# A change to a kernel

A Trainium2 kernel in raw Bass. Each change is traced through the code before it is run; then its result is given, and at the end why.

## The inputs

From the reference program:

~~~python
D_MODEL = 1024
BATCH = 1
SEQ = 256
DEPTH = 1
D_MIX = D_MODEL
ATTN_HEADS = 8
ATTN_HD = 64
ATTN_W = ATTN_HEADS * ATTN_HD
MOBA_BLOCK = 256
MOBA_TOPK = 3
Q_BLOCK = 128
REC_HEADS = 4
REC_DK = 128
REC_DV = 128
REC_W = REC_HEADS * REC_DK
REC_VW = REC_HEADS * REC_DV
REC_CHUNK = 64
PEER_HEADS = 8
PEER_NKEYS = 128
PEER_N = PEER_NKEYS * PEER_NKEYS
PEER_DKEY = 256
PEER_TOPK = 16
PEER_TOKEN_BLOCK = 128
NORM_EPS = 1e-6
IN_WIDTHS = [ATTN_W, ATTN_W, ATTN_W, REC_W, REC_W, REC_VW, REC_VW]
IN_COLS = sum(IN_WIDTHS)
IN_SPLITS = [int(c) for c in np.cumsum(IN_WIDTHS)[:-1]]
DEPTH_2 = 2
CHUNK = 64
HEAD_DIM = 64
CONV_WIDTH = D_MODEL // 2
LRU_WIDTH = D_MODEL // 2
CONV_GROUPS = CONV_WIDTH // HEAD_DIM
LRU_HEADS = LRU_WIDTH // HEAD_DIM
SHORT_CONV_K = 3
LRU_CONV_K = 4
RG_C = 8.0
SB_HEADS = D_MODEL // HEAD_DIM
D_FF = ((8 * D_MODEL // 3 + 255) // 256) * 256
N_MOD = 6
EPS = 1e-6
_drawn_inputs = setup_inputs
def setup_inputs(seed=0):
    out = dict(first_inputs(seed))
    for name, value in second_inputs(seed + 1).items():
        if name != "x":
            out[name + "_2"] = value
    return out
def setup_inputs(seed=0):
    import zlib
    import numpy as np
    out = dict(_drawn_inputs(seed))
    spreads = {}
    factors = {'norm2_g': 4.53,
     'l0_mix_norm_2': 5.714,
     'l0_conv_b_b_2': 64.0,
     'l0_rg_a_b_2': 200.0,
     'l0_rg_x_b_2': 200.0,
     'l0_ffn_norm_2': 43.364,
     'l1_mix_norm_2': 200.0,
     'l1_q_norm_2': 200.0,
     'l1_k_norm_2': 200.0,
     'l1_ffn_norm_2': 53.483}
    for name, (base, spread) in spreads.items():
        noise = np.random.default_rng([zlib.crc32(name.encode()), seed]).standard_normal(out[name].shape)
        drawn = base * np.exp(spread * noise) if base else spread * noise
        out[name] = __import__('jax').numpy.asarray(drawn.astype(out[name].dtype))
    for name, factor in factors.items():
        out[name] = (out[name] * factor).astype(out[name].dtype)
    return out
~~~

## The kernel

This version passes the check below. Parts that the changes do not touch are left out, as marked.

~~~python
from contextlib import ExitStack
import numpy as np
import concourse.bass as bass
from concourse import mybir
F32 = mybir.dt.float32
F32R = mybir.dt.float32r
I32 = mybir.dt.int32
U32 = mybir.dt.uint32
ALU = mybir.AluOpType
ACT = mybir.ActivationFunctionType
AX = mybir.AxisListType
P = 128
D = 1024
T = 256
KT = D // P
# ... lines 16 to 20 left out
FF = 2816
FU = FF // P
LH, LW = 4, 512
# ... lines 24 to 43 stand in the diff
COL = {}
_at = 0
for _name, _n in COLS:
# ... lines 47 to 52 left out
def build(nc, xT, cols_d, w_d, alibi_d, masks_d, ident_d, tri_d, blk_d, sbmask_d, iota_d, subk_d, rg_d,
          u_d, v_d, out):
    with ExitStack() as ctx:
        def sb(name, shape, dt=F32):
            return ctx.enter_context(nc.sbuf_tensor(name, shape, dt))
        def sem(name):
            return ctx.enter_context(nc.semaphore(name))
        psum = ctx.enter_context(nc.psum_tensor("psum", [P, 8 * 512], F32))
        bank = [psum[:, 512 * i:512 * i + 512] for i in range(8)]
# ... lines 62 to 68 stand in the diff
        lnv = sb("lnv", [P, T])
        cols = sb("cols", [P, NCOLS])
        ones = sb("ones", [P, P])
        ident = sb("ident", [P, P])
        mcol = sb("mcol", [P, 96])
        gain = sb("gain", [P, 4, 8])
# ... lines 75 to 81 stand in the diff
        def place(base, items, on=arena):
            at, arena = base, on
            for name, shape, *dt in items:
                n = int(np.prod(shape))
                v = arena[:, at:at + n]
                if dt:
                    v = v.bitcast(dt[0])
                if len(shape) == 2:
                    v = v.rearrange("p (a b) -> p a b", b=shape[1])
                elif len(shape) == 3:
                    v = v.rearrange("p (a b c) -> p a b c", b=shape[1], c=shape[2])
                S[name] = v
                at += n
            assert at <= on.shape[1], (at, items[0][0])
            return at
        place(0, [("qf", (4, 256)), ("fT", (4, 256)), ("lf", (4, 256)), ("kk", (4, 256)), ("cum", (4, 256)),
                  ("D0", (4, 256)), ("D1", (4, 256)), ("K0", (4, 256)), ("K1", (4, 256)),
                  ("Q0", (4, 256)), ("Q1", (4, 256)), ("irow", (2, 512)), ("grow", (2, 512)),
                  ("qa", (4, 256)), ("ka", (4, 256)), ("va", (2, 512)), ("STd", (4, 2, 128)), ("ST01", (4, 128)),
# ... lines 101 to 115 stand in the diff
        second = sb("second", [P, 12544])
        for n, shape in [(f"{n}{i}", [P, 256]) for i in (0, 1) for n in ("fh", "fl")] + \
                        [("yh", [P, KT, T]), ("yl", [P, KT, T]), ("xl", [P, KT, T])] + \
                        [(f"{n}{i}", [P, 2048]) for i in (0, 1) for n in ("whi", "wlo")] + \
                        [(f"{n}{i}", [P, 1024]) for i in (0, 1) for n in ("dhi", "dlo")]:
            tensor = sb(n, shape)
            S[n] = tensor[:, :, :] if len(shape) == 3 else tensor[:, :]
        xl = S["xl"]
        place(0, [("rxp", (4, 259)), ("gg", (4, 256)), ("ac", (4, 256)), ("prod", (4, 258)), ("xr", (4, 256)),
# ... lines 125 to 134 left out
        def r32(ap):
            return ap.bitcast(F32R)
        def col(name, i=0, n=1):
            return cols[:, COL[name][0] + i:COL[name][0] + i + n]
        x_in = sem("x_in")
        const_in = sem("const_in")
        peer_in = sem("peer_in")
        late_in = sem("late_in")
        landed = [sem(f"landed{i}") for i in range(RING)]
        unit_done = sem("unit_done")
        unit_out = [sem(f"unit_out{i}") for i in range(2)]
        ffn_used = sem("ffn_used")
        ffn_silu = sem("ffn_silu")
        bank_full = sem("bank_full")
        norm_sq, norm_sum, norm_rs, norm_out = (sem(n) for n in (
            "norm_sq", "norm_sum", "norm_rs", "norm_out"))
        h_new = sem("h_new")
        dve_seq, act_seq, pool_seq = sem("dve_seq"), sem("act_seq"), sem("pool_seq")
        hg_f, hg_lf, hg_kk, hg_cum, hg_d, hg_e, hg_kq, hg_ps, hg_st = (sem(n) for n in (
            "hg_f", "hg_lf", "hg_kk", "hg_cum", "hg_d", "hg_e", "hg_kq", "hg_ps", "hg_st"))
        rec_o, rec_ss, rec_var, rec_rs, rec_row, rec_t, rec_cat = (sem(n) for n in (
            "rec_o", "rec_ss", "rec_var", "rec_rs", "rec_row", "rec_t", "rec_cat"))
        at_s, at_l, at_mx, at_p, at_pn, at_t, at_pt, at_o, at_cat = (sem(n) for n in (
            "at_s", "at_l", "at_mx", "at_p", "at_pn", "at_t", "at_pt", "at_o", "at_cat"))
        hn_t, sc_ps, sc_in, idx_ready, sc_sub, gate_e, act_gelu, wts_ready, acc_ready, po_t = (
            sem(n) for n in ("hn_t", "sc_ps", "sc_in", "idx_ready", "sc_sub", "gate_e",
# ... lines 161 to 168 stand in the diff
        cat0_full, cat0_hi, z_lo = sem("cat0_full"), sem("cat0_hi"), sem("z_lo")
        w_hi, w_lo, d_hi, d_lo, x_hi, x_lo, f_full, f_hi, f_lo = (sem(n) for n in (
            "w_hi", "w_lo", "d_hi", "d_lo", "x_hi", "x_lo", "f_full", "f_hi", "f_lo"))
        qk_sq, qk_sum, qk_ln, qk_rs, qk_ready, z_ps, z_ln, z_sp, z_ls, z_lk, z_af, z_arg, z_w, z_wm, z_o, z_out = (sem(n) for n in (
            "qk_sq", "qk_sum", "qk_ln", "qk_rs", "qk_ready", "z_ps", "z_ln", "z_sp", "z_ls", "z_lk", "z_af", "z_arg", "z_w", "z_wm",
            "z_o", "z_out"))
        stored = sem("stored")
        class Order:
            def __init__(self, eng, s):
                self.eng, self.s, self.n = eng, s, 0
            def mark(self, ins):
                ins.then_inc(self.s, 1)
                self.n += 1
                return self.n
            def wait(self, n=None):
                self.eng.wait_ge(self.s, self.n if n is None else n)
        H_MIX, H_PEER, H_F, H_L0, H_FFN0, H_L1, H_FINAL = 4, 8, 16, 24, 32, 40, 48
        def wait_unit_out(eng, g, it=0):
            for name, base, per in (("outproj", 0, 1), ("l0out", H_F, 2), ("l1out", H_FFN0, 2)):
                if UNIT0[name] <= g < UNIT0[name] + UNITS[name]:
                    eng.wait_ge(h_new, base + per * (g - UNIT0[name] + 1))
                    return
            for f in (0, 1):
                j = g - UNIT0[f"ffn{f}"]
                if 0 <= j < FU:
                    eng.wait_ge(f_full, it * 4 + (FU * f + j + 1))
                    return
            joined = sum(1 for n in ("outproj", "l0out", "ffn0", "l1out") for j in range(UNITS[n])
                         if UNIT0[n] + j <= g and (UNIT0[n] + j) % 2 == g % 2)
            eng.wait_ge(unit_out[g % 2], it * 2 + (g // 2 + 1 - joined))
        def down_done(f, j):
            return (FU - 1) * f + j + 1
        def looped(eng, lo, hi, body):
            n = (hi - lo) // 4
            with eng.Fori(0, n) as it:
                for u in range(4):
                    body(it * 4 + (lo + u), lo + u, it)
            for j in range(lo + 4 * n, hi):
                body(j, j, 0)
        PO_BANK = [6, 7, 1, 2]
        def flat(ap):
            return ap.rearrange("p a b -> p (a b)")
        block = ctx.enter_context(nc.Block())
# ... lines 212 to 218 stand in the diff
                    return
                if b >= SPLIT0:
                    for f, k in (("ffn0", 0), ("ffn1", 1)):
                        if UNIT0[f] <= b < UNIT0[f] + FU:
                            sp.wait_ge(d_lo, it * 4 + (b - UNIT0[f] + 1 + FU * k))
# ... lines 224 to 241 stand in the diff
                    load(0, g0 + j, w_d[name][j])
                def body(j, u, it):
                    wait_slot(g0 + u, it)
                    load(0, g0 + u, w_d[name][j])
                if n > 4:
                    looped(sp, 4, n, body)
            sp.wait_ge(h_new, H_FINAL)
            sp.dma_start(out, hT[:, :, :]).then_inc(stored, 16)
            sp.wait_ge(stored, 16)
        @block.gpsimd
        def _(pool):
            seq = Order(pool, pool_seq)
            g = nc.gpsimd
            g.memset(ones[:, :], 1.0).then_inc(x_in, 16)
# ... lines 256 to 260 left out
            seq.wait()
            pool.wait_ge(hg_f, 4)
            g.tensor_scalar(flat(S["kk"]), flat(S["fT"]), -1.0, 1.0, ALU.mult, ALU.add).then_inc(hg_kk, 1)
            pool.wait_ge(hg_kk, 1)
            for i, b in enumerate(LEVELS):
# ... lines 266 to 276 left out
                g.tensor_tensor(kd[:, :, 0, :], kk[:, :, 0, :], E[:, :, 0, :], ALU.mult).then_inc(hg_kq, 1)
                g.tensor_tensor(qd[:, :, 1, :], qf[:, :, 1, :], E[:, :, 1, :], ALU.mult).then_inc(hg_kq, 1)
            pool.wait_ge(h_new, H_MIX)
            g.dma_start(S["subk"], subk_d).then_inc(peer_in, 16)
            g.dma_start(S["iota"], iota_d).then_inc(peer_in, 16)
            for ph in range(4):
# ... lines 283 to 287 left out
                for k in range(SLOTS):
                    n = ph * SLOTS + k
                    if n >= GRING and n % 2 == 0:
                        pool.wait_ge(rows_used, n - GRING + 2)
                    g.indirect_dma_start(S["rows"][:, n % GRING, :], None, table,
                                         bass.IndirectOffsetOnAxis(S["idx"][:, tt, k:k + 1], 0)
                                         ).then_inc(row_in[n % GRING], 16)
            pool.wait_ge(h_new, H_F)
# ... lines 296 to 299 left out
            g.tensor_tensor(flat(S["ix"]), flat(S["iT"]), flat(S["xr"]), ALU.mult).then_inc(lru_ix, 1)
# ... lines 301 to 305 left out
            for h in range(SBH):
# ... lines 307 to 309 left out
                g.tensor_tensor(w, w, m, ALU.mult).then_inc(z_wm, 1)
        @block.scalar
        def _(act):
# ... lines 313 to 316 left out
            def norm(n, need_h, xn_free=None, shift=None):
                if n not in (0, 3):
                    load_log_exp()
                if need_h and shift is None:
                    act.wait_ge(h_new, need_h)
                for k in range(KT):
                    if shift is not None:
                        act.wait_ge(h_new, need_h - KT + k + 1)
                    a.activation(sq[:, k, :], hT[:, k, :], ACT.Square).then_inc(norm_sq, 1)
                act.wait_ge(norm_sum, n + 1)
                seq.mark(a.activation(lnv[:, :], NORM[:, 0:T], ACT.Ln, scale=1.0 / D, bias=col("eps")))
                seq.wait()
                a.activation(rstd[:, :], lnv[:, :], ACT.Exp, scale=-0.5).then_inc(norm_rs, 1)
                if shift is not None:
                    for k in range(KT):
                        act.wait_ge(norm_out, 8 * (n - 1) + k + 1)
                        if k == 0:
                            act.wait_ge(unit_done, xn_free)
                        a.activation(r32(xh[:, k, :]), sq[:, k, :], ACT.Identity, bias=shift[:, k:k + 1]
                                     ).then_inc(x_hi, 1)
            def split(g, it=0):
# ... lines 338 to 349 stand in the diff
            load_log_exp()
            act.wait_ge(x_in, 48)
            norm(0, 0)
            a.activation(silc[:, :], col("c", 0, 8), ACT.Silu).then_inc(silc_ready, 1)
# ... lines 354 to 357 left out
            act.wait_ge(lam_a, 1)
            a.activation(small[:, 8:12], small[:, 4:8], ACT.Sigmoid).then_inc(lam_b, 1)
# ... lines 360 to 373 left out
            def at_copy(i):
# ... lines 375 to 377 left out
                a.activation(flat(S[f"PT{i % 2}"]), bank[5][:, :], ACT.Copy).then_inc(at_pt, 1)
# ... lines 379 to 401 left out
            seq.mark(a.activation(S["osm"][:, 40:48], S["osm"][:, 32:40], ACT.Ln, scale=1.0 / P, bias=col("eps")))
            seq.wait()
            a.activation(S["osm"][:, 48:56], S["osm"][:, 40:48], ACT.Exp, scale=-0.5).then_inc(rec_rs, 1)
            for tt in range(TT):
                act.wait_ge(rec_t, tt + 1)
                for h in range(RH):
                    a.activation(S["cat"][:, 4 + h, tt * P:(tt + 1) * P], bank[4 + tt][:, h * P:(h + 1) * P],
                                 ACT.Copy, scale=col("recg", h)).then_inc(rec_cat, 1)
# ... lines 410 to 429 stand in the diff
            act.wait_ge(lam_a, 2)
            seq.mark(a.activation(small[:, 24:28], small[:, 20:24], ACT.Exp, scale=-1.0))
            seq.wait()
            a.activation(small[:, 28:32], small[:, 24:28], ACT.Ln, bias=col("one")).then_inc(lam_b, 1)
            for tt in range(TT):
                act.wait_ge(rows_used, SLOTS * (2 * tt + 1))
                if tt:
                    act.wait_ge(wts_ready, 1)
                a.activation(S["gel"], S["act"][:, tt, :], ACT.Gelu).then_inc(act_gelu, 1)
# ... lines 439 to 445 stand in the diff
                act.wait_ge(unit_done, G0 + j + 1)
                a.activation(S["rxp"][:, 2 * j:2 * j + 2, 3:259],
                             bank[(G0 + j) % 2][:, :].rearrange("p (a t) -> p a t", a=2), ACT.Copy
                             ).then_inc(unit_out[(G0 + j) % 2], 1)
# ... lines 450 to 456 left out
            for b in range(8):
                act.wait_ge(rg_ps, b // 2 + 1)
                dst = S["rT"] if b < 4 else S["iT"]
                a.activation(dst[:, b % 4, :], bank[2 + b // 2][:, 256 * (b % 2):256 * (b % 2) + 256], ACT.Sigmoid,
                             bias=col("ba" if b < 4 else "bx", b % 4)).then_inc(rg_sig, 1)
# ... lines 462 to 473 left out
            a.activation(flat(S["l2"]), flat(S["tT"]), ACT.Ln, bias=col("one")).then_inc(lru_l, 1)
# ... lines 475 to 491 left out
            def silu(f):
                G0 = UNIT0[f"ffn{f}"]
                n0 = FU * f
                def hidden(j, u, it):
                    act.wait_ge(unit_done, it * 4 + (G0 + u + 1))
# ... lines 497 to 502 left out
                    a.activation(r32(S[f"fh{u % 2}"]), S[f"fa{u % 2}"], ACT.Copy).then_inc(f_hi, 1)
# ... lines 504 to 541 left out
            def z_first(h):
# ... lines 543 to 545 left out
                seq.wait()
                seq.mark(a.activation(S[f"ez{b}"], S[f"az{b}"], ACT.Exp, scale=-1.0))
                seq.wait()
                if h >= 2:
                    act.wait_ge(z_sp, h - 1)
                a.activation(S[f"lz{b}"], S[f"ez{b}"], ACT.Ln, bias=col("one")).then_inc(z_ln, 1)
# ... lines 552 to 556 left out
            def z_copy(pr):
                act.wait_ge(z_o, 2 * pr + 2)
                a.activation(r32(S["oTh"][:, pr, :]), bank[6 + pr % 2][:, 0:256], ACT.Copy).then_inc(z_out, 1)
# ... lines 560 to 573 left out
        def _(dve):
            v = nc.vector
            seq = Order(dve, dve_seq)
            def norm(n, gains, dst):
                dve.wait_ge(norm_rs, n + 1)
                for k in range(KT):
                    ins = v.scalar_tensor_tensor(dst[:, k, :], hT[:, k, :], gains[:, k:k + 1], rstd[:, :],
                                                 ALU.mult, ALU.mult)
                    ins.then_inc(h_new if dst is hT else norm_out, 1)
            def norm_split(n, gains, shift):
                dve.wait_ge(norm_sum, n + 1)
                norm(n, gains, sq)
                for k in range(KT):
                    dve.wait_ge(x_hi, 8 * (n - 3) + k + 1)
                    v.scalar_tensor_tensor(r32(xl[:, k, :]), sq[:, k, :], shift[:, k:k + 1], xh[:, k, :],
# ... lines 589 to 601 stand in the diff
            dve.wait_ge(x_in, 48)
            v.tensor_tensor(small[:, 4:8], col("lb", 0, 4), col("lb", 4, 4), ALU.subtract).then_inc(lam_a, 1)
            v.tensor_scalar(small[:, 16:20], col("lam", 0, 4), -1.0, None, ALU.mult).then_inc(dve_seq, 1)
            seq.n += 1
# ... lines 606 to 611 stand in the diff
            wait_unit_out(dve, 2)
            wait_unit_out(dve, 3)
            for h in range(RH):
                v.tensor_scalar(S["fT"][:, h, :], S["fT"][:, h, :], small[:, 12 + h:13 + h], small[:, 8 + h:9 + h],
                                ALU.mult, ALU.add).then_inc(hg_f, 1)
            seq.mark(v.memset(flat(S["D1"]), 1.0))
            seq.wait()
# ... lines 619 to 645 left out
            def at_logits(i):
# ... lines 647 to 650 left out
                v.tensor_tensor(S[f"L{b}"], bank[4][:, :], S["alibi"][:, i, :], ALU.add).then_inc(at_l, 1)
# ... lines 652 to 657 left out
                seq.wait()
                v.tensor_scalar(m, m, -1.0, None, ALU.mult).then_inc(at_mx, 1)
            def at_norm(i):
# ... lines 661 to 666 left out
                seq.wait()
                for h in range(nh):
                    p = S[f"P{b}"][:, h * w:(h + 1) * w]
                    v.tensor_scalar(p, p, s[:, h:h + 1], None, ALU.mult).then_inc(at_pn, 1)
# ... lines 671 to 682 left out
            for u in range(4, 14):
                if u in (6, 7):
                    read_unit(u, flat(S["ka"][:, 2 * (u - 6):2 * (u - 6) + 2, :]))
                if u in (8, 9, 10, 11):
                    c = u % 2
                    dst = S["va"] if u < 10 else S["irow"]
                    dve.wait_ge(unit_done, u + 1)
                    v.tensor_copy(dst[:, :, 256 * c:256 * c + 256],
                                  bank[u % 2][:, :].rearrange("p (a n) -> p a n", a=2)).then_inc(unit_out[u % 2], 1)
                if 0 <= u - 12 < 6:
                    at_store(u - 12)
# ... lines 694 to 699 stand in the diff
                    dve.wait_ge(hg_ps, 9)
                    dve.wait_ge(hg_st, 15)
                    for c in range(2):
                        o = S["STd"][:, 2 * c:2 * c + 2, :, :].rearrange("p a b t -> p (a b) t")
# ... lines 704 to 716 stand in the diff
            dve.wait_ge(rec_rs, 1)
            wait_unit_out(dve, 12)
            wait_unit_out(dve, 13)
            for tt in range(TT):
                o = S[f"orow{tt}"]
                r = S["osm"][:, 48 + 4 * tt:52 + 4 * tt].unsqueeze(2).broadcast_to([P, RH, P])
                seq.mark(v.tensor_tensor(o, bank[2 + tt][:, :].rearrange("p (h e) -> p h e", h=RH), r, ALU.mult))
                seq.wait()
# ... lines 725 to 734 stand in the diff
                seq.mark(last)
                seq.wait()
                for i in range(n):
# ... lines 738 to 740 left out
                seq.wait()
# ... lines 742 to 744 left out
                seq.wait()
# ... lines 746 to 749 left out
            for tt in range(TT):
# ... lines 751 to 753 left out
                seq.wait()
# ... lines 755 to 759 left out
                seq.wait()
                seq.mark(top16(S["cand"], S["cand2"], S["sc"], S["pos"], PH))
                seq.wait()
                seq.mark(v.tensor_scalar(S["posa"], flat(S["pos"]), 4, None, ALU.logical_shift_right))
                seq.mark(v.tensor_scalar(S["posb"], flat(S["pos"]), 15, None, ALU.bitwise_and))
                seq.wait()
                seq.mark(v.tensor_copy(S["fa"], S["posa"]))
                seq.mark(v.tensor_copy(S["fb"], S["posb"]))
                seq.wait()
                f4 = S["if16"].rearrange("p (h c) i -> p h c i", c=2)
                oh = S["oh"]
                for c, (f, e) in enumerate(((S["fa"], S["e1"]), (S["fb"], S["e2"]))):
                    seq.mark(v.tensor_tensor(oh, f.unsqueeze(2).broadcast_to([P, SLOTS, 16]),
                                             S["iota"].unsqueeze(1).broadcast_to([P, SLOTS, 16]), ALU.is_equal))
                    seq.wait()
# ... lines 775 to 777 left out
                    seq.wait()
                    seq.mark(v.tensor_reduce(e, oh, AX.X, ALU.add))
                    seq.wait()
                seq.mark(v.scalar_tensor_tensor(S["e1"], S["e1"], float(NK), S["e2"], ALU.mult, ALU.add))
                seq.wait()
                v.tensor_copy(S["idx"][:, tt, :], S["e1"]).then_inc(idx_ready, 1)
# ... lines 784 to 787 left out
            for ph in range(4):
                tt = ph // 2
                for k in range(SLOTS):
                    n = ph * SLOTS + k
                    row = S["rows"][:, n % GRING, :]
                    dve.wait_ge(row_in[n % GRING], 16 * (n // GRING + 1))
# ... lines 794 to 798 left out
                    if k < 2:
                        v.tensor_scalar(vacc[k], row, w, None, ALU.mult).then_inc(rows_used, 1)
# ... lines 801 to 804 left out
                if ph % 2 == 0:
# ... lines 806 to 808 left out
                    seq.mark(v.tensor_reduce(t8, g3, AX.X, ALU.add))
                    seq.wait()
                    seq.mark(v.reciprocal(t8, t8))
                    seq.wait()
                    seq.mark(v.tensor_tensor(g3, g3, t8.unsqueeze(2).broadcast_to([P, PH, 16]), ALU.mult))
                    seq.wait()
                    dve.wait_ge(act_gelu, tt + 1)
# ... lines 816 to 828 stand in the diff
                    seq.wait()
                    v.tensor_tensor(S["acc"][:, tt, :], vacc[1], S["acc"][:, tt, :], ALU.add).then_inc(acc_ready, 1)
                    dve.wait_ge(acc_ready, tt + 1)
            dve.wait_ge(lam_b, 2)
            seq.mark(v.scalar_tensor_tensor(small[:, 40:44], small[:, 16:20], 0.0, small[:, 28:32], ALU.max, ALU.add))
            seq.wait()
            seq.mark(v.tensor_scalar(small[:, 32:36], small[:, 40:44], 8.0, None, ALU.mult))
            seq.mark(v.tensor_scalar(small[:, 36:40], small[:, 40:44], -8.0, None, ALU.mult))
# ... lines 837 to 847 left out
            dve.wait_ge(h_new, H_F)
            dve.wait_ge(mcol_ready, 4)
# ... lines 850 to 856 left out
            for k in range(4):
                for b in range(LH):
                    src = S["rxp"][:, b, k:k + T]
# ... lines 860 to 868 left out
                if k < 3:
                    seq.wait()
# ... lines 871 to 874 left out
            for j in (6, 7):
                dve.wait_ge(unit_done, G0 + j + 1)
                wait_unit_out(dve, G0 + j - 2)
                c = 2 * (j - 6)
                v.tensor_tensor(S["prod"][:, c:c + 2, 2:258],
                                bank[(G0 + j) % 2][:, :].rearrange("p (a t) -> p a t", a=2),
                                S["ac"][:, c:c + 2, :], ALU.mult).then_inc(unit_out[(G0 + j) % 2], 1)
# ... lines 882 to 886 left out
            for k in range(3):
                for b in range(4):
                    src = S["prod"][:, b, k:k + T]
# ... lines 890 to 895 left out
                seq.wait()
            dve.wait_ge(lru_l, 2)
            v.tensor_tensor(flat(S["l1"]), flat(S["l1"]), flat(S["l2"]), ALU.subtract).then_inc(lru_d, 1)
            for j in (8, 9):
                dve.wait_ge(unit_done, G0 + j + 1)
                c = 2 * (j - 8)
                v.tensor_tensor(flat(S["cv"][:, c:c + 2, :]), bank[(G0 + j) % 2][:, :],
                                flat(S["cv"][:, c:c + 2, :]), ALU.mult).then_inc(unit_out[(G0 + j) % 2], 1)
# ... lines 904 to 907 left out
            seq.wait()
# ... lines 909 to 911 left out
            seq.wait()
# ... lines 913 to 929 left out
            def swiglu(f, m0):
                G0 = UNIT0[f"ffn{f}"]
                def hidden(j, u, it):
# ... lines 933 to 939 left out
                    v.tensor_tensor(r32(fl), fa, fh, ALU.subtract).then_inc(f_lo, 1)
# ... lines 941 to 968 left out
            for i in range(8):
                dst = flat((S["qT"] if i < 4 else S["kT"])[:, 2 * (i % 4):2 * (i % 4) + 2, :])
                dve.wait_ge(qk_rs, i + 1)
                v.scalar_tensor_tensor(dst, dst, small[:, 44:45] if i < 4 else col("kn"), S["rsh"][:, i, :],
                                       ALU.mult, ALU.mult).then_inc(qk_ready, 1)
# ... lines 974 to 976 left out
            def z_first(h):
# ... lines 978 to 980 left out
                v.scalar_tensor_tensor(S[f"sp{b}"], z, 0.0, S[f"lz{b}"], ALU.max, ALU.add).then_inc(z_sp, 1)
# ... lines 982 to 985 left out
                v.tensor_tensor(S[f"lk{b}"], S[f"sp{b}"], S["sbmask"][:, 0, :], ALU.mult).then_inc(z_lk, 1)
                v.scalar_tensor_tensor(S[f"ls{b}"], z, 1.0, S[f"sp{b}"], ALU.mult, ALU.subtract).then_inc(z_ls, 1)
            def z_second(h):
# ... lines 989 to 991 left out
                v.tensor_tensor(S[f"ls{b}"], S[f"ls{b}"], bank[4 + b][:, 0:384], ALU.add).then_inc(z_arg, 1)
# ... lines 993 to 1008 left out
        def _(pe):
            t = nc.tensor
            def norm(n):
                for k in range(KT):
                    pe.wait_ge(norm_sq, 8 * n + k + 1)
                    ins = t.matmul(NORM[:, 0:T], ones[:, :], sq[:, k, :], start=(k == 0), stop=(k == KT - 1))
                ins.then_inc(norm_sum, 1)
            def unit_start(g, it=0, regs=False):
                pe.wait_ge(landed[g % RING], it * 16 + 16 * (g // RING + 1))
# ... lines 1018 to 1024 stand in the diff
                            pe.wait_ge(ready[0], ready[1] + k + 1)
                        ins = t.matmul(bank[g % 2][:, b * T:(b + 1) * T], w[:, b, k, :], src[:, k, :],
# ... lines 1027 to 1033 stand in the diff
                                       src[:, k, tt * P:(tt + 1) * P], w[:, :, k, :],
                                       start=(k == 0), stop=(k == KT - 1))
                ins.then_inc(unit_done, 1)
            THREE = ((0, 0), (0, 1), (1, 0))
            def split_features(g, hi, lo, ready=None):
                pe.wait_ge(w_lo, g - SPLIT0 + 1)
                wait_unit_out(pe, g - 2)
                w = [S[f"{n}{g % 2}"].rearrange("p (b k c) -> p b k c", b=2, k=KT) for n in ("whi", "wlo")]
# ... lines 1042 to 1049 left out
                ins.then_inc(unit_done, 1)
            def split_rows(g, hi, lo):
                pe.wait_ge(w_lo, g - SPLIT0 + 1)
# ... lines 1053 to 1060 left out
                ins.then_inc(unit_done, 1)
            pe.wait_ge(x_in, 48)
            norm(0)
            def level(i):
# ... lines 1065 to 1072 left out
                for h in range(RH):
# ... lines 1074 to 1077 left out
                    for tt in range(TT):
                        at = (2 * (h % 2) + tt) * P
# ... lines 1080 to 1105 left out
            def at_out(i):
# ... lines 1107 to 1114 left out
                for c in range(2 if i < 4 else 4):
                    h = at_head(i, c)
                    for kt in range(2 if i < 4 else 1):
# ... lines 1118 to 1129 stand in the diff
                    pe.wait_ge(const_in, 48)
                if 0 <= u - 10 < 6:
                    at_transpose(u - 10)
                if 0 <= u - 8 < 6:
# ... lines 1134 to 1143 stand in the diff
            for tt in range(TT):
                for h in range(RH):
                    o = bank[2 + tt][:, h * P:(h + 1) * P]
# ... lines 1147 to 1161 left out
            pe.wait_ge(at_cat, 6)
            pe.wait_ge(rec_cat, 8)
            for j in range(4):
# ... lines 1165 to 1177 stand in the diff
                ins.then_inc(hn_t, 1)
            wait_unit_out(pe, UNIT0["peerq"] + 6)
            wait_unit_out(pe, UNIT0["peerq"] + 7)
            pe.wait_ge(peer_in, 32)
            for q in range(8):
                tt = q // 4
                if q >= 2:
                    pe.wait_ge(sc_in, q - 1)
                for c in range(4):
                    hc = 4 * (q % 4) + c
# ... lines 1188 to 1217 stand in the diff
                if q == 0:
                    pe.wait_ge(rows_used, 3 * SLOTS)
                for k in range(4):
                    at = (4 * half + k) * P
                    ins = t.transpose(bank[PO_BANK[q]][:, k * P:(k + 1) * P], S["acc"][:, tt, at:at + P], ident[:, :])
                ins.then_inc(po_t, 1)
            norm(2)
            norm(3)
# ... lines 1226 to 1242 left out
            def swiglu(f):
                G0 = UNIT0[f"ffn{f}"]
                def gate_up(j, u, it):
                    g = G0 + u
                    pe.wait_ge(w_lo, it * 4 + (g - SPLIT0 + 1))
# ... lines 1248 to 1260 left out
                    ins.then_inc(unit_done, 1)
# ... lines 1262 to 1277 left out
                def both(j, u, it):
                    gate_up(j, u, it)
                    down(j - 1, u - 1, it)
# ... lines 1281 to 1354 left out
def layout(I):
# ... lines 1356 to 1358 left out
    w["outproj"] = tiles(I["w_out"][0])
    w["peerq"] = tiles(I["peer_wq"][0])
    ada = [I[f"l{i}_ada_w_2"].reshape(8, 128, 16, 384).transpose(2, 1, 0, 3).reshape(16, 128, 3072) for i in (0, 1)]
    w["ada"] = np.concatenate(ada, axis=0)
    w["l0in"] = tiles(I["l0_w_in_2"])[[8, 9, 6, 7, 2, 3, 4, 5, 0, 1]]
    w["l0out"] = tiles(I["l0_w_out_2"])
    w["ffn0"] = ffn_tiles(*(I[f"l0_ffn_w_{n}_2"] for n in ("gate", "up", "down")))
    w["qkv"] = tiles(I["l1_w_qkv_2"])
    w["l1out"] = tiles(I["l1_w_out_2"])
    w["ffn1"] = ffn_tiles(*(I[f"l1_ffn_w_{n}_2"] for n in ("gate", "up", "down")))
# ... lines 1369 to 1404 left out
    before = (s < t).astype(np.float32)
# ... lines 1406 to 1422 left out
    build(nc, w_d=weights, out=out, **aps)
    r = _run(nc, [arrays], core_ids=[0])
    return np.ascontiguousarray(r.results[0]["out"].transpose(1, 0, 2).reshape(1024, 256).T[None])
~~~

## The check

Each version is built for the chip and then run in the instruction-level simulator with its race detector on. The run must end, and the outputs must be finite and agree with the reference within bounds. A version can fail by a data race, a semaphore race, a deadlock, NaN or inf, wrong values, a read of memory that it has not written, or a refusal by the build. The simulator fills memory that was never written with NaN and refuses most reads of bytes that still belong to an earlier tile.

## Change 1, to the kernel above

~~~diff
--- before.py
+++ after.py
@@ -24,20 +24,26 @@
 SBH = 16
 EPS = 1e-6
 NEG = -1e30
-LAYERS = [("inproj", 14), ("outproj", 4), ("peerq", 8), ("ada", 32), ("l0in", 10), ("l0out", 4),
+LAYERS = [("inproj", 14), ("outproj", 4), ("peerq", 8), ("l0in", 10), ("l0out", 4),
           ("ffn0", FU), ("qkv", 12), ("l1out", 4), ("ffn1", FU)]
 UNIT0, UNITS = {}, {}
 _at = 0
 for _name, _n in LAYERS:
     UNIT0[_name], UNITS[_name] = _at, _n
     _at += _n
-UNIT_COLS = {"ada": 3072, "ffn0": 3072, "ffn1": 3072}
 RING = 4
 RING_COLS = 3072
 ADA_COLS = 384
+ADA_UNITS = 32
+ADA_HALF = 4 * ADA_COLS
+ADA_RING = 5
+ADA_AT = {3: 6, **{g: 3 for g in range(4, 13)}, 13: 6, **{g: 2 for g in range(14, 19)}, **{g: 3 for g in range(19, 24)}}
+ADA_DONE = {g: sum(n for at, n in ADA_AT.items() if at <= g) for g in range(-1, 27)}
+ADA_EARLY = {4: 6, 5: 8, 6: 10, 7: 11, 17: 39}
+assert ADA_DONE[26] == 2 * ADA_UNITS
 GRING = 12
 SPLIT0 = UNIT0["l0in"]
-MCOL_AT = 4 * 512
+MCOL_AT = 7 * 512 + 256
 COLS = [("norm1", 8), ("norm2", 8), ("normf", 8), ("lb", 8), ("recg", 4), ("c", 8), ("adab", 96),
         ("mix0", 8), ("ffng0", 8), ("mix1", 8), ("ffng1", 8), ("wa", 12), ("wb", 16), ("bb", 4),
         ("ba", 4), ("bx", 4), ("lam", 4), ("qn", 1), ("kn", 1), ("one", 1), ("eps", 1)]
@@ -62,7 +68,10 @@
         xrow = [psum[:, 1024:2048], psum[:, 3072:4096]]
         vacc = [psum[:, 1024:2048], psum[:, 2048:3072]]
         NORM = bank[7]
-        ring = sb("ring", [P, RING, RING_COLS])
+        ring = sb("ring", [P, RING * RING_COLS])
+        def slot(g, lo, hi):
+            base = (g % RING) * (2048 if g < SPLIT0 else RING_COLS)
+            return ring[:, base + lo:base + hi]
         hT = sb("hT", [P, KT, T])
         sq = sb("sq", [P, KT, T])
         rstd = sb("rstd", [P, T])
@@ -75,7 +84,7 @@
         silc = sb("silc", [P, 8])
         small = sb("small", [P, 64])
         S = {}
-        ARENA = 32000
+        ARENA = 33536
         first = ExitStack()
         xn = first.enter_context(nc.sbuf_tensor("xn", [P, KT, T], F32))
         arena = first.enter_context(nc.sbuf_tensor("arena", [P, ARENA], F32))
@@ -101,15 +110,19 @@
                   ("L0", (512,)), ("L1", (512,)), ("P0", (512,)), ("P1", (512,)), ("PT0", (4, 128)), ("PT1", (4, 128)),
                   ("alibi", (6, 512)), ("masks", (7, 128), I32), ("osq", (4, 128)), ("orow0", (4, 128)),
                   ("orow1", (4, 128)), ("osm", (64,)), ("cat", (8, 256))])
-        place(0, [("qpT", (16, 256))])
-        place(0, [("acc", (2, 1024)), ("rows", (GRING, 1024)),
-                  ("idx", (2, 128), I32), ("gates", (2, 128)), ("act", (2, 128)), ("gel", (128,)),
+        place(0, [("acc", (2, 1024))])
+        place(0, [("qpT", (16, 256)), ("idx", (2, 128), I32), ("gates", (2, 128)), ("act", (2, 128)), ("gel", (128,)),
                   ("wts", (2, 128)), ("tiny", (64,)),
-                  ("mrow", (2, 384)), ("s0", (16, 128)), ("s1", (16, 128)), ("s2", (16, 128)),
+                  ("s0", (16, 128)), ("s1", (16, 128)), ("s2", (16, 128)),
                   ("v16", (16, 16)), ("i16", (16, 16), U32), ("if16", (16, 16)), ("cand", (8, 256)),
                   ("cand2", (8, 256)), ("sc", (8, 16)), ("pos", (8, 16), U32), ("posa", (128,), U32),
                   ("posb", (128,), U32), ("fa", (128,)), ("fb", (128,)), ("e1", (128,)),
-                  ("e2", (128,)), ("subk", (16, 128)), ("iota", (16,))])
+                  ("e2", (128,)), ("subk", (16, 128)), ("iota", (16,)),
+                  ("rows", (GRING, 1024))])
+        ADA_TOP = ARENA - 3 * ADA_HALF
+        ada_slot = [ring[:, RING * 2048 + ADA_HALF * i:RING * 2048 + ADA_HALF * (i + 1)] for i in range(2)] + \
+                   [arena[:, ADA_TOP + ADA_HALF * i:ADA_TOP + ADA_HALF * (i + 1)] for i in range(3)]
+        ada_acc = [ring[:, 11264 + ADA_COLS * i:11264 + ADA_COLS * (i + 1)] for i in range(2)]
         S["oh"] = S["s2"].rearrange("p a b -> p (a b)").rearrange("p (a b) -> p a b", b=16)
         first.close()
         xh = sb("xh", [P, KT, T])
@@ -161,8 +174,9 @@
                              "act_gelu", "wts_ready", "acc_ready", "po_t"))
         row_in = [sem(f"row_in{i}") for i in range(GRING)]
         rows_used = sem("rows_used")
-        silc_ready, mrow_ready, mcol_ps, mcol_ready, lam_a, lam_b = (sem(n) for n in (
-            "silc_ready", "mrow_ready", "mcol_ps", "mcol_ready", "lam_a", "lam_b"))
+        silc_ready, ada_mac, mcol_ps, mcol_ready, lam_a, lam_b = (sem(n) for n in (
+            "silc_ready", "ada_mac", "mcol_ps", "mcol_ready", "lam_a", "lam_b"))
+        ada_in = [sem(f"ada_in{i}") for i in range(ADA_RING)]
         xr_ready, rg_ps, rg_sig, lru_t, lru_c, lru_l, lru_d, lru_s, lru_ix, cat0_ready, ac_ready = (sem(n) for n in (
             "xr_ready", "rg_ps", "rg_sig", "lru_t", "lru_c", "lru_l", "lru_d", "lru_s", "lru_ix", "cat0_ready",
             "ac_ready"))
@@ -212,7 +226,17 @@
         @block.sync
         def _(sp):
             def load(u, g, src, it=0):
-                sp.dma_start(ring[:, g % RING, 0:src.shape[-1]], src).then_inc(landed[g % RING], 16)
+                sp.dma_start(slot(g, 0, src.shape[-1]), src).then_inc(landed[g % RING], 16)
+            ada_next = [0]
+            def load_ada(upto):
+                while ada_next[0] < min(upto, 2 * ADA_UNITS):
+                    i = ada_next[0]
+                    if i >= ADA_RING:
+                        sp.wait_ge(ada_mac, 4 * (i - ADA_RING + 1))
+                    sp.dma_start(ada_slot[i % ADA_RING],
+                                 w_d["ada"][i // 2][:, ADA_HALF * (i % 2):ADA_HALF * (i % 2) + ADA_HALF]
+                                 ).then_inc(ada_in[i % ADA_RING], 16)
+                    ada_next[0] += 1
             def wait_slot(g, it=0):
                 b = g - RING
                 if b < 0:
@@ -224,18 +248,26 @@
                             return
                     sp.wait_ge(w_lo, it * 4 + (b - SPLIT0 + 1))
                     return
+                if g >= SPLIT0:
+                    return
                 sp.wait_ge(unit_done, it * 4 + (b + 1))
             sp.dma_start(cols[:, :], cols_d).then_inc(x_in, 16)
             sp.dma_start(hT[:, :, :], xT).then_inc(x_in, 16)
-            for j in range(UNITS["inproj"]):
-                wait_slot(j)
-                load(0, j, w_d["inproj"][j])
-            for name in ("outproj", "peerq"):
+            for name in ("inproj", "outproj", "peerq"):
                 g0 = UNIT0[name]
                 for j in range(UNITS[name]):
-                    wait_slot(g0 + j)
-                    load(0, g0 + j, w_d[name][j])
-            for name in ("ada", "l0in", "l0out", "ffn0", "qkv", "l1out", "ffn1"):
+                    g = g0 + j
+                    wait_slot(g)
+                    load(0, g, w_d[name][j])
+                    if g == 3:
+                        load_ada(ADA_RING)
+                    if g >= 4:
+                        load_ada(ADA_EARLY[g] if g in ADA_EARLY else ADA_DONE[g - 5] + ADA_RING)
+            load_ada(2 * ADA_UNITS)
+            sp.wait_ge(unit_done, SPLIT0)
+            sp.wait_ge(ada_mac, 8 * ADA_UNITS)
+            sp.wait_ge(mcol_ps, ADA_UNITS)
+            for name in ("l0in", "l0out", "ffn0", "qkv", "l1out", "ffn1"):
                 g0, n = UNIT0[name], UNITS[name]
                 for j in range(4):
                     wait_slot(g0 + j)
@@ -338,12 +370,12 @@
                 act.wait_ge(landed[g % RING], it * 16 + 16 * (g // RING + 1))
                 if g >= SPLIT0 + 2:
                     act.wait_ge(unit_done, it * 4 + (g - 1))
-                a.activation(r32(S[f"whi{g % 2}"]), ring[:, g % RING, 0:2048], ACT.Copy).then_inc(w_hi, 1)
+                a.activation(r32(S[f"whi{g % 2}"]), slot(g, 0, 2048), ACT.Copy).then_inc(w_hi, 1)
             def split_down(f, j, it=0):
                 g = UNIT0[f"ffn{f}"] + j
                 if j >= 2:
                     act.wait_ge(ffn_used, it * 4 + down_done(f, j - 2))
-                a.activation(r32(S[f"dhi{j % 2}"]), ring[:, g % RING, 2048:3072], ACT.Copy).then_inc(d_hi, 1)
+                a.activation(r32(S[f"dhi{j % 2}"]), slot(g, 2048, 3072), ACT.Copy).then_inc(d_hi, 1)
             def read_unit(g, fn, dst, **kw):
                 act.wait_ge(unit_done, g + 1)
                 a.activation(dst, bank[g % 2][:, :], fn, **kw).then_inc(unit_out[g % 2], 1)
@@ -410,20 +442,10 @@
             norm(1, H_MIX)
             for j in range(8):
                 read_unit(UNIT0["peerq"] + j, ACT.Copy, flat(S["qpT"][:, 2 * j:2 * j + 2, :]))
-            G0 = UNIT0["ada"]
-            def ada_row(j, u, it):
-                act.wait_ge(unit_done, it * 4 + (G0 + u + 1))
-                if not isinstance(j, int) or j >= 2:
-                    act.wait_ge(mcol_ps, it * 4 + (u - 1))
-                a.activation(S["mrow"][0:1, u % 2, :], bank[(G0 + u) % 2][0:1, 0:ADA_COLS], ACT.Copy
-                             ).then_inc(unit_out[(G0 + u) % 2], 1)
             for q in range(8):
                 act.wait_ge(sc_ps, q + 1)
                 a.activation(flat(S[f"s{q // 4}"][:, 4 * (q % 4):4 * (q % 4) + 4, :]), bank[4 + q % 2],
                              ACT.Copy).then_inc(sc_in, 1)
-            for j in range(4):
-                ada_row(j, j, 0)
-            looped(act, 4, 32, ada_row)
             for tt in range(TT):
                 act.wait_ge(sc_sub, tt + 1)
                 a.activation(S["gates"][:, tt, :], S["gates"][:, tt, :], ACT.Exp).then_inc(gate_e, 1)
@@ -439,7 +461,7 @@
             norm(2, H_PEER)
             split(SPLIT0)
             split(SPLIT0 + 1)
-            norm(3, H_F, UNIT0["ada"], shift=mcol[:, 0:8])
+            norm(3, H_F, UNIT0["l0in"], shift=mcol[:, 0:8])
             G0 = UNIT0["l0in"]
             act.wait_ge(h_new, H_F)
             for j in range(2):
@@ -589,13 +611,32 @@
                                            ALU.add, ALU.subtract).then_inc(x_lo, 1)
             def split(g, it=0):
                 dve.wait_ge(w_hi, it * 4 + (g - SPLIT0 + 1))
-                v.tensor_tensor(r32(S[f"wlo{g % 2}"]), ring[:, g % RING, 0:2048], S[f"whi{g % 2}"],
+                v.tensor_tensor(r32(S[f"wlo{g % 2}"]), slot(g, 0, 2048), S[f"whi{g % 2}"],
                                 ALU.subtract).then_inc(w_lo, 1)
             def split_down(f, j, it=0):
                 g, n = UNIT0[f"ffn{f}"] + j, FU * f + j
                 dve.wait_ge(d_hi, it * 4 + (n + 1))
-                v.tensor_tensor(r32(S[f"dlo{j % 2}"]), ring[:, g % RING, 2048:3072], S[f"dhi{j % 2}"],
+                v.tensor_tensor(r32(S[f"dlo{j % 2}"]), slot(g, 2048, 3072), S[f"dhi{j % 2}"],
                                 ALU.subtract).then_inc(d_lo, 1)
+            ada_next = [0]
+            def ada_halves(n):
+                for i in range(ada_next[0], ada_next[0] + n):
+                    m, w, acc = i // 2, ada_slot[i % ADA_RING], ada_acc[i // 2 % 2]
+                    dve.wait_ge(ada_in[i % ADA_RING], 16 * (i // ADA_RING + 1))
+                    if i == 0:
+                        dve.wait_ge(silc_ready, 1)
+                    if i % 2 == 0 and m >= 2:
+                        dve.wait_ge(mcol_ps, m - 1)
+                    for j in range(4):
+                        k = 4 * (i % 2) + j
+                        wk = w[:, ADA_COLS * j:ADA_COLS * (j + 1)]
+                        if k == 0:
+                            v.tensor_scalar(acc, wk, silc[:, k:k + 1], None, ALU.mult).then_inc(ada_mac, 1)
+                        else:
+                            dve.wait_ge(ada_mac, 8 * m + k)
+                            v.scalar_tensor_tensor(acc, wk, silc[:, k:k + 1], acc, ALU.mult, ALU.add
+                                                   ).then_inc(ada_mac, 1)
+                ada_next[0] += n
             def read_unit(g, dst):
                 dve.wait_ge(unit_done, g + 1)
                 v.tensor_copy(dst, bank[g % 2][:, :]).then_inc(unit_out[g % 2], 1)
@@ -606,6 +647,7 @@
             seq.wait()
             v.tensor_tensor(small[:, 20:24], small[:, 16:20], col("lam", 0, 4), ALU.max).then_inc(lam_a, 1)
             norm(0, col("norm1", 0, 8), xn)
+            ada_halves(ADA_AT[3])
             dve.wait_ge(lam_b, 1)
             seq.mark(v.tensor_scalar(small[:, 12:16], small[:, 8:12], -1.0, 1.0, ALU.mult, ALU.add))
             seq.wait()
@@ -694,6 +736,7 @@
                 i = u - 4
                 if i < 7:
                     level_diff(i + 1)
+                ada_halves(1)
                 if i < 8:
                     level_keep(i)
                 if i == 8:
@@ -704,13 +747,18 @@
                         m = ident[:, :].bitcast(I32).unsqueeze(1).broadcast_to([P, 4, P])
                         v.copy_predicated(o, m, bank[2 + c][:, :].rearrange("p (a t) -> p a t", a=4)
                                           ).then_inc(hg_st, 1)
+                ada_halves(1)
                 if 0 <= u - 8 < 6:
                     at_logits(u - 8)
                 if 0 <= u - 9 < 6:
                     at_norm(u - 9)
+                ada_halves(1)
+            ada_halves(2)
             at_norm(5)
             for i in (2, 3, 4, 5):
                 at_store(i)
+                if i == 3:
+                    ada_halves(1)
             for tt in range(TT):
                 dve.wait_ge(rec_ss, tt + 1)
                 v.tensor_reduce(S["osm"][:, 32 + 4 * tt:36 + 4 * tt], S["osq"], AX.X, ALU.add).then_inc(rec_var, 1)
@@ -725,10 +773,19 @@
                 v.tensor_tensor(flat(o), flat(o), S["grow"][:, tt, :], ALU.mult).then_inc(rec_row, 1)
             for j in range(4):
                 g = UNIT0["outproj"] + j
+                ada_halves(ADA_AT[g])
                 dve.wait_ge(unit_done, g + 1)
                 h2 = flat(hT[:, 2 * j:2 * j + 2, :])
                 v.tensor_tensor(h2, bank[g % 2][:, :], h2, ALU.add).then_inc(h_new, 1)
             norm(1, col("norm2", 0, 8), xn)
+            for g in range(UNIT0["peerq"], UNIT0["peerq"] + 6):
+                ada_halves(ADA_AT[g])
+            dve.wait_ge(mcol_ps, ADA_UNITS)
+            seq.mark(v.tensor_tensor(mcol[:, :], psum[:, MCOL_AT:MCOL_AT + 96], col("adab", 0, 96), ALU.add))
+            seq.wait()
+            for i, (n, c) in enumerate((("mix0", 8), ("ffng0", 32), ("mix1", 56), ("ffng1", 80))):
+                v.scalar_tensor_tensor(gain[:, i, :], mcol[:, c:c + 8], 1.0, col(n, 0, 8), ALU.add, ALU.mult
+                                       ).then_inc(mcol_ready, 1)
             def top16(vals, work, top, pos, n):
                 for i in range(n):
                     last = v.max(top[:, i, 0:8], vals[:, i, :])
@@ -816,13 +873,6 @@
                     v.tensor_tensor(S["wts"][:, tt, :], S["gel"], S["gates"][:, tt, :], ALU.mult
                                     ).then_inc(wts_ready, 1)
                     dve.wait_ge(wts_ready, tt + 1)
-                    if ph == 0:
-                        dve.wait_ge(mcol_ps, 32)
-                        seq.mark(v.tensor_tensor(mcol[:, :], psum[:, MCOL_AT:MCOL_AT + 96], col("adab", 0, 96), ALU.add))
-                        seq.wait()
-                        for i, (n, c) in enumerate((("mix0", 8), ("ffng0", 32), ("mix1", 56), ("ffng1", 80))):
-                            v.scalar_tensor_tensor(gain[:, i, :], mcol[:, c:c + 8], 1.0, col(n, 0, 8), ALU.add, ALU.mult
-                                                   ).then_inc(mcol_ready, 1)
                 else:
                     dve.wait_ge(rows_used, SLOTS * (ph + 1))
                     seq.mark(v.tensor_copy(S["acc"][:, tt, :], vacc[0]))
@@ -1018,7 +1068,7 @@
                 if g >= 2:
                     wait_unit_out(pe, g - 2, it)
             def features(g, src, ready=None):
-                w = ring[:, g % RING, 0:2048].rearrange("p (b k c) -> p b k c", b=2, k=KT)
+                w = slot(g, 0, 2048).rearrange("p (b k c) -> p b k c", b=2, k=KT)
                 for b in range(2):
                     for k in range(KT):
                         if ready is not None and b == 0:
@@ -1027,7 +1077,7 @@
                                        start=(k == 0), stop=(k == KT - 1))
                 ins.then_inc(unit_done, 1)
             def rows(g, src):
-                w = ring[:, g % RING, 0:2048].rearrange("p (b k c) -> p b k c", b=2, k=KT)
+                w = slot(g, 0, 2048).rearrange("p (b k c) -> p b k c", b=2, k=KT)
                 for tt in range(TT):
                     for k in range(KT):
                         ins = t.matmul(bank[g % 2][:, tt * 256:tt * 256 + 256].rearrange("p (b c) -> p b c", b=2),
@@ -1118,12 +1168,23 @@
                         ins = t.matmul(bank[6][p0:p0 + 64, c * P:(c + 1) * P], S["va"][:, kt, h * HD:(h + 1) * HD],
                                        pt[:, 2 * c + kt if i < 4 else c, :], start=(kt == 0), stop=(i >= 4 or kt == 1))
                 ins.then_inc(at_o, 1)
+            ada_next = [0]
+            def ada_columns(g, units=None):
+                for m in range(ada_next[0], ADA_DONE[g] // 2 if units is None else units):
+                    pe.wait_ge(ada_mac, 8 * m + 8)
+                    for c in range(3):
+                        at = MCOL_AT + 3 * m + c
+                        ins = t.matmul(psum[:, at:at + 1], ada_acc[m % 2][:, c * P:(c + 1) * P], ones[:, 0:1],
+                                       start=True, stop=True)
+                    ins.then_inc(mcol_ps, 1)
+                    ada_next[0] = m + 1
             for u in range(14):
                 unit_start(u)
                 if u < 8:
                     features(u, xn, (norm_out, 0) if u == 0 else None)
                 else:
                     rows(u, xn)
+                ada_columns(u - 1)
                 if u >= 4 and u - 4 < 9:
                     level(u - 4)
                 if u == 10:
@@ -1134,10 +1195,12 @@
                     at_scores(u - 8)
                 if 0 <= u - 11 < 6:
                     at_out(u - 11)
+            ada_columns(13, 17)
             at_transpose(4)
             at_out(3)
             at_transpose(5)
             at_out(4)
+            ada_columns(13, 18)
             pe.wait_ge(hg_st, 17)
             wait_unit_out(pe, 10)
             wait_unit_out(pe, 11)
@@ -1165,13 +1228,18 @@
                 g = UNIT0["outproj"] + j
                 unit_start(g)
                 features(g, S["cat"])
+                ada_columns(g - 1)
             norm(1)
             for j in range(8):
                 g = UNIT0["peerq"] + j
                 unit_start(g)
                 features(g, xn, (norm_out, 8) if j == 0 else None)
+                ada_columns(g - 1)
+            ada_columns(UNIT0["peerq"] + 7)
             for q in range(4):
                 tt, b = q // 2, [2, 3, 6, 7][q]
+                if q == 3:
+                    pe.wait_ge(mcol_ready, 1)
                 for k in range(4):
                     ins = t.transpose(bank[b][:, k * P:(k + 1) * P],
                                       xn[:, 4 * (q % 2) + k, tt * P:(tt + 1) * P], ident[:, :])
@@ -1188,30 +1256,6 @@
                     ins = t.matmul(bank[4 + q % 2][:, c * P:(c + 1) * P],
                                    S["qpT"][:, hc, tt * P:(tt + 1) * P], S["subk"][:, hc, :], start=True, stop=True)
                 ins.then_inc(sc_ps, 1)
-            pe.wait_ge(silc_ready, 1)
-            G0 = UNIT0["ada"]
-            def ada_unit(j, u, it):
-                g = G0 + u
-                pe.wait_ge(landed[g % RING], it * 16 + 16 * (g // RING + 1))
-                wait_unit_out(pe, g - 2, it)
-                w = ring[:, g % RING, :].rearrange("p (k c) -> p k c", k=KT)
-                for k in range(KT):
-                    ins = t.matmul(bank[g % 2][0:1, 0:ADA_COLS], silc[:, k:k + 1], w[:, k, :],
-                                   start=(k == 0), stop=(k == KT - 1))
-                ins.then_inc(unit_done, 1)
-            def ada_column(j, u, it):
-                wait_unit_out(pe, G0 + u, it)
-                for c in range(3):
-                    at = j * 3 + (c + MCOL_AT)
-                    o = psum[:, at:at + 1] if isinstance(at, int) else psum[:, bass.ds(at, 1)]
-                    ins = t.matmul(o, S["mrow"][0:1, u % 2, c * P:(c + 1) * P], ones[0:1, 0:1], start=True, stop=True)
-                ins.then_inc(mcol_ps, 1)
-            ada_unit(0, 0, 0)
-            def both(j, u, it):
-                ada_unit(j, u, it)
-                ada_column(j - 1, u - 1, it)
-            looped(pe, 1, 32, both)
-            ada_column(31, 31, 0)
             for q in range(4):
                 tt, half = q // 2, q % 2
                 pe.wait_ge(acc_ready, tt + 1)
~~~

### Trace

1. Diff order.
- Constants: "ada" leaves LAYERS, so SPLIT0 becomes 26. Also an ADA schedule, and MCOL_AT = 3840 (bank 7, columns 256 to 351).
- `ring` flattened, with `slot()`; ARENA 33536; second arena map reordered; `ada_slot`, `ada_acc`.
- Semaphores: `mrow_ready` out; `ada_mac` and `ada_in` x5 in.
- SP: `load_ada`, a new `wait_slot` return, and three waits before l0in.
- ACT: `ada_row` and its loop removed; the `xn_free` argument of `norm(3, ...)` is now `UNIT0["l0in"]`; `slot`.
- DVE: `ada_halves` calls; the mcol/gain block moved ahead of `top16`.
- PE: `ada_columns`; the old ada matmuls removed; a `mcol_ready` wait at q == 3.

2. Totals. ADA_AT sums 6 + 9*3 + 6 + 5*2 + 5*3 = 64, so the assert holds. DVE calls: 6, ten trips of 3 (36), +2 (38), +1 (39), four outproj units of 2 (47), then g=18..23 give 2+15 (64). This matches ADA_DONE.

3. Space, in floats per partition. Persistent: ring 12288, hT and sq 4096, rstd and lnv 512, cols 220, ones and ident 256, mcol 96, gain 32, silc 8, small 64, together 17572. Adding xn 2048 and arena 33536 gives 53156, or 212624 bytes. The Trainium skill's SBUF page gives about 208 KiB usable. The margin is about 200 bytes, which covers rounding `cols` from 880 to 896. The later set (xh through dlo) is 34048, below xn plus arena, 35584.

4. Do the new buffers overlap live ones? Units below 26 use ring 0..8191. `ada_slot` 0 and 1 take 8192..11263 and the accs 11264..12031, under 12288. Arena slots start at 33536 - 4608 = 28928. The first map sums: 11 tensors 11264; irow/grow 13312; qa/ka/va 16384; STd and ST01 17920; L and P 19968; PT 20992; alibi 24064; masks 24960; osq and orow 26496; osm 26560; cat 28608. It ends 320 below the slots.

5. Second map: qpT 0..4095, iota ends at 19408, rows run to 31696. Rows 9 to 11 overlie ada slots 2 and 3. The gathers read `S["idx"]`, written on DVE after all 64 halves, each of which waited for its DMA; the wait line of that gather is left out. `acc` overlies qpT, but it is written after the weighted sums, which follow the score matmuls through idx. subk is loaded at H_MIX, after the recurrent and attention data reached cat and outproj.

6. Math and operands. Layout of ada is (unit, p, k, 384), so half i holds k = 4*(i%2)+j. `ada_acc` is the per-partition sum of w*silc. The matmul with `ones[:, 0:1]` sums partitions into column 3m+c, the same column as before. All operands are fp32, the output starts at partition 0, and the DVE ops are SBUF only. `silc` is guarded by `silc_ready` at i == 0; PE no longer reads it. The mcol add has one PSUM input.

7. Accumulator order. Each k > 0 waits `ada_mac >= 8*m + k`, so the previous write is complete. PE waits 8m+8. Overwriting acc for m waits `mcol_ps >= m-1`, meaning unit m-2 was consumed. `ada_in[i%5]` has one DMA in flight: the next waits `4*(i-4)`, which is the end of half i-5.

8. Can DVE and PE lock? The first six halves include m=2, needing mcol_ps 1. PE supplies it at u=4 after features(4), once ada_mac is 8. DVE has issued norm(0) by then, and units 0 to 3 need no later DVE read in the printed lines. Middle trip u=5: halves 9..11, m=5 needs 4; PE at u=5 runs DONE[4]//2 = 4, needing only half 7. u=13: halves 33..35, m=17 needs 16; DONE[12]//2 = 16. After the loop, half 36 needs 17, given by `ada_columns(13, 17)`, before at_transpose(5), which needs at_norm(5). Half 38 needs 18, given after at_out(4), while DVE has already stored piece 3. g=14: half 40 needs 19 = 39//2. g=18: half 48 needs 23 = 47//2. g=23: half 62 needs 30 = 61//2.

9. Does SP feed in time? At g=4 it loads to 6 (ada_mac 4); g=5 to 8 (12); g=6 to 10 (20, needing m=2, which PE can reach with unit 4 landed); g=7 to 11. At u=5 half 11 needs 12 loads: g=9 brings 14 after unit_done 6, PE's own u=5 matmul. Half 35 needs 36: g=17 brings 39 after unit_done 14, and load 38 waits only half 33. Half 40: g=18 loads to 44 after unit_done 15, waiting half 38. g=20: half 54 needs 55, g=24 gives 57 after unit_done 21. The last four follow g=25. Each `ada_mac` wait that SP makes for a load names earlier DVE work.

10. Bank 7. NORM is columns 0..255 of the same bank. The Trainium skill's PSUM page says `first_mm` clears the bank's bits and not its data; norm groups finish contiguously on PE before column matmuls. ACT's Ln read of norm 1 precedes norm_rs and norm_out, and features(18) waits norm_out 9 before `ada_columns(17)`. Norm 0 closes likewise at unit 0. DVE reads mcol after mcol_ps 32; PE next writes bank 7 at hn_t q == 3, behind `mcol_ready`, which follows the read's `seq.wait()`. Banks used by some level lines are left out; printed consumers there use banks 2 to 6.

11. Removed waits and renumbering. Dropping 32 units keeps g%2 and g%4 and the landed counts continuous (unit 26: slot 2, seventh load). l0in loads now wait unit_done 26, ada_mac 256 and mcol_ps 32, covering every old ring byte despite the new 3072 stride. The early return in `wait_slot` affects only b = 22..25. Unit 25's bank 1 is released through `wait_unit_out(peerq+7)` before PO_BANK reuses it. ACT's xn guard names unit_done 26, peerq's end.

12. Late writers over moved rows: whi and dhi overlie rows, but ACT's `split(SPLIT0)` follows norm(2, H_PEER), after every row is consumed. Whether left-out lines still use UNIT_COLS is not shown.

13. No fault follows from the printed lines. The riskiest access is the mcol columns sharing bank 7 with NORM and the hn transposes; `pe.wait_ge(mcol_ready, 1)` and the norm_out wait close it. The forecast is a pass, with residual risk in the space margin of about 200 bytes and unseen lines.

Verdict before the run: it passes the check (chance of passing: 85 in 100).

### Result

The version passed the check. It also gave the right result on a Trainium2 chip.

## Why change 1 passed

A near version deadlocked:

~~~text
DeadlockException: Deadlock detected!
simulate(): machine quiescent with 33 timeline(s) still parked — deadlock:
  core 0 I-158: parked on SemWait { wait: SyncWait { sync_type: semaphore, id: 108, ant_name: Some("unit_done"), wait_mode: sem_ge_imm, wait_value: Some(15), wait_reg: None }, receive_overhead_ns: 0 }
  core 0 I-2424: parked on SemWait { wait: SyncWait { sync_type: semaphore, id: 133, ant_name: Some("rec_var"), wait_mode: sem_ge_imm, wait_value: Some(1), wait_reg: None }, receive_overhead_ns: 8 }
[cut]
~~~

From that version to this one:

~~~diff
--- before.py
+++ after.py
@@ -40,5 +40,5 @@
 ADA_AT = {3: 6, **{g: 3 for g in range(4, 13)}, 13: 6, **{g: 2 for g in range(14, 19)}, **{g: 3 for g in range(19, 24)}}
 ADA_DONE = {g: sum(n for at, n in ADA_AT.items() if at <= g) for g in range(-1, 27)}
-ADA_EARLY = {4: 6, 5: 8, 6: 10, 7: 11}
+ADA_EARLY = {4: 6, 5: 8, 6: 10, 7: 11, 17: 39}
 assert ADA_DONE[26] == 2 * ADA_UNITS
 GRING = 12
~~~

The easiest place to break was half 38. On DVE, `ada_halves(1)` under `if i == 3:` stands before the `rec_var` increments, and it waits on `ada_in` for the 39th load.

The rule comes from the code: SP issues in order, so that load must precede any SP wait that depends on DVE passing half 38. `17: 39` does this. At g=17 SP has waited for `unit_done` 14, and load 38 itself needs only `ada_mac` 4*(38-5+1) = 136, the end of half 33.

Without the entry, g=17 loads up to ADA_DONE[12] + ADA_RING = 33 + 5 = 38, halves 0 to 37. SP then goes to g=18, where `wait_slot` waits for `unit_done` 15, the end of unit 14. That first outproj unit follows `pe.wait_ge(rec_cat, 8)`; rec_cat needs ACT, which needs `rec_var`, which DVE issues only after half 38. The loop closes.

The near message fits: I-158 parked on `unit_done` 15 is likely SP, and I-2424 on `rec_var` 1 likely ACT. It prints no DVE wait before the cut. The message shows a deadlock; the link through half 38 is read from the code.

This version ran correctly in the simulator and on the chip; the near version on a chip is not run.

The trace in hindsight. Step 9 decided it: "g=17 brings 39 after unit_done 14, and load 38 waits only half 33" is exactly the margin that the near version lacked. The step did not say that the default there is 38, or that the next SP wait closes a cycle.



Step 5 rested on the left-out wait of the gather, step 10 on left-out level lines, step 12 on possible unseen uses of UNIT_COLS, and step 3 took the printed tensors as all of them. The build and both runs settle the space doubt and any unseen use of UNIT_COLS, and showed no trouble from the other left-out lines.

To carry over. When loads for a side computation are interleaved on one in-order queue, check for each consumer wait that its load is issued before the first queue wait that depends on work behind that consumer.
